# A change to a kernel

A Trainium2 kernel in Tile for eight cores. Each change is traced through the code before it is run; then its result is given, and at the end why.

## The reference

~~~python
import jax, jax.numpy as jnp
from jax import lax
import numpy as np
D_MODEL = 2048
BATCH = 1
SEQ = 256
DEPTH = 1
N_MEM = 256
EPS = 1e-5
D_MIX = D_MODEL
D_A = D_MIX // 2
D_B = D_MIX - D_A
CHUNK = 128
A_GROUPS = 8
A_GROUP_DIM = D_A // A_GROUPS
HEAD_DIM = 64
B_Q_HEADS = D_B // HEAD_DIM
B_KV_HEADS = 2
B_GROUP = B_Q_HEADS // B_KV_HEADS
WINDOW = 128
BLOCK = 128
X_HEADS = 4
X_HEAD_DIM = D_MODEL // X_HEADS
D_FF = 5632
IN_COLS = 2 * D_A + D_B + 2 * B_KV_HEADS * HEAD_DIM
NEG = -1e30
kernel_name = "hybrid_sgu_swa_sink_macaron_layer"
def rmsnorm(x, g):
    xf = x.astype(jnp.float32)
    y = xf * lax.rsqrt(jnp.mean(xf * xf, axis=-1, keepdims=True) + EPS)
    return (y * g.astype(jnp.float32)).astype(x.dtype)
def swiglu(x, w_gate, w_up, w_down):
    return (jax.nn.silu(x @ w_gate) * (x @ w_up)) @ w_down
def spatial_gating(z_uv, g_v, w_s, b_s):
    b, s, _ = z_uv.shape
    z = jax.nn.gelu(z_uv, approximate=False)
    u, v = z[..., :D_A], z[..., D_A:]
    v = rmsnorm(v, g_v)
    v = v.reshape(b, s // CHUNK, CHUNK, A_GROUPS, A_GROUP_DIM)
    causal = jnp.tril(jnp.ones((CHUNK, CHUNK), dtype=bool))
    ws = jnp.where(causal[None], w_s, jnp.zeros_like(w_s))
    sv = jnp.einsum('gts,bnsgc->bntgc', ws, v) + jnp.transpose(b_s)[None, None, :, :, None]
    return u * sv.reshape(b, s, D_A)
def window_attention_sinks(q, k, v, sinks):
    b, s, _ = q.shape
    nb = s // BLOCK
    q = q.reshape(b, nb, BLOCK, B_KV_HEADS, B_GROUP, HEAD_DIM)
    k = k.reshape(b, nb, BLOCK, B_KV_HEADS, HEAD_DIM)
    v = v.reshape(b, nb, BLOCK, B_KV_HEADS, HEAD_DIM)
    pad = ((0, 0), (1, 0), (0, 0), (0, 0), (0, 0))
    kk = jnp.concatenate([jnp.pad(k, pad)[:, :-1], k], axis=2)
    vv = jnp.concatenate([jnp.pad(v, pad)[:, :-1], v], axis=2)
    scores = jnp.einsum('bnqkgd,bnskd->bnkgqs', q, kk,
                        preferred_element_type=jnp.float32) * (HEAD_DIM ** -0.5)
    qpos = jnp.arange(BLOCK)[:, None] + BLOCK
    kpos = jnp.arange(2 * BLOCK)[None, :]
    diff = qpos - kpos
    band = (diff >= 0) & (diff < WINDOW)
    first = (jnp.arange(nb)[:, None, None] == 0) & (kpos[None] < BLOCK)
    mask = band[None] & ~first
    scores = jnp.where(mask[None, :, None, None], scores, NEG)
    sink = jnp.broadcast_to(
        sinks.astype(jnp.float32).reshape(1, 1, B_KV_HEADS, B_GROUP, 1, 1),
        scores.shape[:-1] + (1,))
    probs = jax.nn.softmax(jnp.concatenate([scores, sink], axis=-1), axis=-1)[..., :-1]
    out = jnp.einsum('bnkgqs,bnskd->bnqkgd', probs.astype(vv.dtype), vv)
    return out.reshape(b, s, D_B)
def cross_attention(hn, memn, w_q, w_kv, w_o):
    b, s, _ = hn.shape
    m = memn.shape[1]
    q = (hn @ w_q).reshape(b, s, X_HEADS, X_HEAD_DIM)
    kv = memn @ w_kv
    k = kv[..., :D_MODEL].reshape(b, m, X_HEADS, X_HEAD_DIM)
    v = kv[..., D_MODEL:].reshape(b, m, X_HEADS, X_HEAD_DIM)
    scores = jnp.einsum('bshd,bmhd->bhsm', q, k,
                        preferred_element_type=jnp.float32) * (X_HEAD_DIM ** -0.5)
    probs = jax.nn.softmax(scores, axis=-1).astype(v.dtype)
    out = jnp.einsum('bhsm,bmhd->bshd', probs, v).reshape(b, s, D_MODEL)
    return out @ w_o
def setup_float32(seed: int = 0) -> dict:
    key = jax.random.key(0)
    ks = jax.random.split(key, 32)
    L, D, F = DEPTH, D_MODEL, D_FF
    def nrm(k, shape, scale):
        return jax.random.normal(k, shape, dtype=jnp.float32) * scale
    def gain(k, shape):
        return 1.0 + 0.05 * jax.random.normal(k, shape, dtype=jnp.float32)
    return {
        "x": nrm(ks[0], (BATCH, SEQ, D), 1.0),
        "mem": nrm(ks[1], (BATCH, N_MEM, D), 1.0),
        "g_ffn1": gain(ks[2], (L, D)),
        "w1_gate": nrm(ks[3], (L, D, F), D ** -0.5),
        "w1_up": nrm(ks[4], (L, D, F), D ** -0.5),
        "w1_down": nrm(ks[5], (L, F, D), F ** -0.5),
        "g_mix": gain(ks[6], (L, D)),
        "w_in": nrm(ks[7], (L, D, IN_COLS), D ** -0.5),
        "g_v": gain(ks[8], (L, D_A)),
        "w_s": nrm(ks[9], (L, A_GROUPS, CHUNK, CHUNK), 0.5 * CHUNK ** -0.5),
        "b_s": 1.0 + 0.1 * jax.random.normal(ks[10], (L, A_GROUPS, CHUNK), dtype=jnp.float32),
        "sinks": nrm(ks[11], (L, B_Q_HEADS), 0.5),
        "g_a_out": gain(ks[12], (L, D_A)),
        "g_b_out": gain(ks[13], (L, D_B)),
        "w_out": nrm(ks[14], (L, D_MIX, D), D_MIX ** -0.5),
        "g_x": gain(ks[15], (L, D)),
        "g_mem": gain(ks[16], (L, D)),
        "w_xq": nrm(ks[17], (L, D, D), D ** -0.5),
        "w_xkv": nrm(ks[18], (L, D, 2 * D), D ** -0.5),
        "w_xo": nrm(ks[19], (L, D, D), D ** -0.5),
        "g_ffn2": gain(ks[20], (L, D)),
        "w2_gate": nrm(ks[21], (L, D, F), D ** -0.5),
        "w2_up": nrm(ks[22], (L, D, F), D ** -0.5),
        "w2_down": nrm(ks[23], (L, F, D), F ** -0.5),
        "g_final": gain(ks[24], (D,)),
    }
def reference_float32(x, mem, g_ffn1, w1_gate, w1_up, w1_down, g_mix, w_in, g_v, w_s, b_s,
              sinks, g_a_out, g_b_out, w_out, g_x, g_mem, w_xq, w_xkv, w_xo,
              g_ffn2, w2_gate, w2_up, w2_down, g_final):
    o_q = 2 * D_A
    o_k = o_q + D_B
    o_v = o_k + B_KV_HEADS * HEAD_DIM
    h = x
    for l in range(DEPTH):
        h = h + 0.5 * swiglu(rmsnorm(h, g_ffn1[l]), w1_gate[l], w1_up[l], w1_down[l])
        z = rmsnorm(h, g_mix[l]) @ w_in[l]
        y_a = spatial_gating(z[..., :o_q], g_v[l], w_s[l], b_s[l])
        y_b = window_attention_sinks(z[..., o_q:o_k], z[..., o_k:o_v], z[..., o_v:], sinks[l])
        y = jnp.concatenate([rmsnorm(y_a, g_a_out[l]), rmsnorm(y_b, g_b_out[l])], axis=-1)
        h = h + y @ w_out[l]
        h = h + cross_attention(rmsnorm(h, g_x[l]), rmsnorm(mem, g_mem[l]),
                                w_xq[l], w_xkv[l], w_xo[l])
        h = h + 0.5 * swiglu(rmsnorm(h, g_ffn2[l]), w2_gate[l], w2_up[l], w2_down[l])
    return rmsnorm(h, g_final)
_drawn_inputs = setup_float32
def setup_float32(seed=0):
    import zlib
    import numpy as np
    out = dict(_drawn_inputs(seed))
    spreads = {}
    factors = {'g_v': 7.448, 'sinks': 4.316, 'g_x': 8.0, 'g_mem': 8.0, 'g_ffn2': 3.952}
    for name, (base, spread) in spreads.items():
        noise = np.random.default_rng([zlib.crc32(name.encode()), seed]).standard_normal(out[name].shape)
        drawn = base * np.exp(spread * noise) if base else spread * noise
        out[name] = __import__('jax').numpy.asarray(drawn.astype(out[name].dtype))
    for name, factor in factors.items():
        out[name] = (out[name] * factor).astype(out[name].dtype)
    return out
def setup_inputs():
    return {k: jnp.asarray(v).astype(jnp.bfloat16) for k, v in setup_float32(0).items()}
def reference(**inputs):
    out = reference_float32(**{k: v.astype(jnp.float32) for k, v in inputs.items()})
    return jax.tree.map(lambda v: v.astype(jnp.bfloat16), out)
~~~

## The kernel

This version passes the check below. Parts that the changes do not touch are left out, as marked.

~~~python
import ml_dtypes
import numpy as np
import concourse.tile as tile
import concourse.bass as bass
from concourse import mybir
from concourse.masks import make_identity
BF = mybir.dt.bfloat16
FP = mybir.dt.float16
F32 = mybir.dt.float32
C8 = ("core_a", "core_b", "hbm")
C4 = ("core_a", "core_b")
AF = mybir.ActivationFunctionType
# ... lines 13 to 34 left out
class K:
    def __init__(self, tc, ins, outs):
        self.tc, self.nc, self.ins, self.out = tc, tc.nc, ins, outs[0]
    def ps(self, shape, dt=F32, name="bank"):
        return self.pp.tile(shape, dt, tag="b", name=name)
    def wload(self, out, in_):
        d = self.nc.sync.dma_start(out=out, in_=in_)
        q = self.wq
        if len(q) >= self.depth:
            self.tc.add_manual_dep(
                d.ins, q[-self.depth].ins.name,
                mybir.DependencyInfo(mybir.DependencyClass.Sync, mybir.DependencyReason.DATA),
                reason="queue depth")
        q.append(d)
        if self.gate is not None:
            self.tc.add_manual_dep(
                d.ins, self.gate.ins.name,
                mybir.DependencyInfo(mybir.DependencyClass.Sync, mybir.DependencyReason.DATA),
                reason="paced load")
            self.gate = None
        return d
# ... lines 56 to 64 left out
    def diag(self, col, n, name):
        d = self.tmp.tile([128, n, 128], F32, tag="diag", name=name)
        for i in range(n):
            self.nc.vector.tensor_scalar(out=d[:, i], in0=self.identF, scalar1=col[:, i:i + 1], scalar2=None, op0=ALU.mult)
        return d
    def bcast(self, d, n, out):
        p = self.ps([128, n * 128])
        self.nc.tensor.matmul(p[:], self.onesF[:], d[:].rearrange("p a b -> p (a b)"), start=True, stop=True)
        self.nc.vector.tensor_copy(out, p[:])
    def send(self, out, in_, pat="R p f -> S p R f", rearrange=False):
        cc = self.cc
        s = cc.sems[self.nsem]
        self.nsem += 1
        kw = {"rearrange": pat} if rearrange else {"repeat": pat}
        inc = cc.remote_dma_broadcast_einops(out, in_, remote_sem=s, **kw)
        return (s, inc, out)
    def recv(self, tok):
        s, inc, out = tok
        self.cc.wait_inc(s, inc, acquire=[out])
    FT = (320, 448, 576, 0, 128, 256)
    def load_gu(self, w, gate, up):
# ... lines 86 to 88 left out
        for a, b in ks:
            self.wload(w[:, a:b, 1024:1408], g[:, a:b, 320:704])
            self.wload(w[:, a:b, 576:1024], u[:, a:b, 256:704])
        for a, b in ks:
            self.wload(w[:, a:b, 256:576], g[:, a:b, 0:320])
            self.wload(w[:, a:b, 0:256], u[:, a:b, 0:256])
    def gu_cols(self, j, x):
        f = self.FT[j]
# ... lines 97 to 107 stand in the diff
        nc.vector.tensor_tensor(out=t[0:rows], in0=gate, in1=rsb[0:rows], op=ALU.mult)
        s = tmp.tile([128, 256], F32, tag="gs", name="gs")
        nc.scalar.activation(s[0:rows], t[0:rows], AF.Silu)
        u = tmp.tile([128, 256], F32, tag="gup", name="gup")
        upr = rsb[128 - rows:128]
        nc.vector.tensor_tensor(out=u[0:rows], in0=up, in1=upr, op=ALU.mult)
        nc.vector.tensor_tensor(out=dst, in0=s[0:rows], in1=u[0:rows], op=ALU.mult)
    def gate_up(self, w, rhs, korder, rsb_fn, split, mid=None, done=None, order=(0, 1), late=None):
        nc = self.nc
        rsb = None
        for pos, c in enumerate(order):
            njs = (3, 2)[c]
            banks = [self.ps([128, 2, 256], name="gu") for _ in range(njs)]
            tail = self.ps([128, 256], name="gut") if c == 1 else None
            def mm(j, ki):
                k = korder[ki]
# ... lines 124 to 130 stand in the diff
            for ki in range(split):
                for j in range(njs):
                    mm(j, ki)
                if tail is not None:
                    mmt(ki)
                if pos == 0 and ki == 3 and mid is not None:
                    mid()
            if rsb is None:
                rsb = rsb_fn()
            elif late is not None:
                late()
            for j in range(njs):
                for ki in range(split, 16):
                    mm(j, ki)
                a = self.acts.tile([128, 256], FP, tag="act%d" % (3 * c + j), name="act")
                self.act_piece(banks[j][:, 0], banks[j][:, 1], 128, rsb, a[:])
                done(3 * c + j, a)
            if tail is not None:
                for ki in range(split, 16):
                    mmt(ki)
                a = self.acts.tile([64, 256], FP, tag="act5", name="act")
                self.act_piece(tail[0:64], tail[64:128], 64, rsb, a[:])
                done(5, a)
# ... lines 154 to 160 left out
    def fill(self, ns):
        while ns > 0 and self.fillers:
            try:
                ns -= next(self.fillers[0])
            except StopIteration:
                self.fillers.pop(0)
    def build(self):
        tc, nc, ins = self.tc, self.nc, self.ins
# ... lines 169 to 175 stand in the diff
        mm, V, S, P = nc.tensor.matmul, nc.vector, nc.scalar, nc.gpsimd
        W1 = big.tile([128, 16, 1408], BF, tag="gu", name="W1")
        WD1 = big.tile([128, 5, 2048], BF, tag="wd", name="WD1")
        WD1t = big.tile([64, 2048], BF, tag="wdt", name="WD1t")
        xT = big.tile([128, 16, 256], FP, tag="t8a", name="xT")
        xn = big.tile([128, 2, 2048], BF, tag="t8b", name="xn")
        win_t = big.tile([128, 16, 576], BF, tag="win", name="win_t")
        self.actall = [rb.tile([128, 8, 256], FP, name="actall%d" % j) for j in range(6)]
        H0 = [rb.tile([128, 8, 256], FP, name="H0%d" % i) for i in range(2)]
        H1 = [rb.tile([128, 8, 256], FP, name="H1%d" % i) for i in range(2)]
        ssma = rb.tile([128, 8, 2], F32, name="ssma")
        ss1a = [rb.tile([128, 8, 1], F32, name="ss1a%d" % i) for i in range(2)]
        ssva = [rb.tile([128, 8, 1], F32, name="ssva%d" % i) for i in range(2)]
        ssya = [rb.tile([128, 8, 2], F32, name="ssya%d" % i) for i in range(2)]
# ... lines 190 to 193 left out
        F, Pall = H0, H0[1][:, :, 0:256]
        Kall, Vall, parts, Mall = self.actall[2:4], self.actall[0:2], self.actall[0:2], self.actall[4:6]
# ... lines 196 to 201 left out
            nc.scalar.dma_start(out=xn[:, 1, c * 1024:(c + 1) * 1024], in_=x[128:256, c * 1024:(c + 1) * 1024])
        identF = sm.tile([128, 128], F32, name="identF")
        make_identity(nc, identF[:])
        identF = identF[:]
        self.identF = identF
        identB = sm.tile([128, 128], BF, name="identB")
# ... lines 208 to 213 stand in the diff
        P.memset(onesB[:], 1.0)
        self.nhalf = sm.tile([128, 4], F32, name="nhalf")
        P.memset(self.nhalf[:], -0.5)
        self.junk = sm.tile([128, 1], F32, name="junk")
        self.load_gu(W1, ins["w1_gate"], ins["w1_up"])
        mo = sm.tile([128, 2, 256], BF, name="mo")
        self.wload(mo[:], ins["mem"][0].rearrange("(h p) f -> p h f", p=128)[:, :, bass.ds(pid * 256, 256)])
        xo = sm.tile([128, 2, 256], BF, name="xo")
        self.wload(xo[:], x.rearrange("(h p) f -> p h f", p=128)[:, :, bass.ds(pid * 256, 256)])
        for r, n, nm in ((0, 2, "g_mem"), (2, 2, "g_mix"), (4, 2, "g_x"), (6, 2, "g_ffn2"), (8, 1, "g_v"), (9, 1, "g_a_out"), (10, 1, "g_b_out")):
            nc.gpsimd.dma_start(out=gsB[r:r + n], in_=ins[nm].rearrange("a (k p) -> (a k) p", p=128))
        wsn = sm.tile([128, 128], BF, name="wsn")
        nc.gpsimd.dma_start(out=wsn[:], in_=ins["w_s"][0, 0])
        bsb = sm.tile([128, 128], BF, name="bsb")
        nc.gpsimd.dma_start(out=bsb[:], in_=ins["b_s"][0].to_broadcast([128, 128]))
        gfb = sm.tile([128, 256], BF, name="gfb")
# ... lines 230 to 242 stand in the diff
        V.tensor_copy(gT[:, 0:16], gp[:])
        gmem, gmix, gx, gf2 = gT[:, 16:18], gT[:, 18:20], gT[:, 20:22], gT[:, 22:24]
        gv, ga, gb = gT[:, 24:25], gT[:, 25:26], gT[:, 26:27]
        def transposes(k0, on_act):
            p = self.ps([128, 4, 256], BF, name="tp")
            for kk in range(4):
                for h in range(2):
                    nc.tensor.transpose(p[:, kk, h * 128:(h + 1) * 128], xn[:, h, (k0 + kk) * 128:(k0 + kk + 1) * 128], identB[:])
            if not on_act:
                V.tensor_tensor(out=xT[:, k0:k0 + 4], in0=p[:], in1=gT[:, k0:k0 + 4].unsqueeze(2).to_broadcast([128, 4, 256]), op=ALU.mult)
            else:
                for kk in range(4):
                    S.activation(xT[:, k0 + kk], p[:, kk], AF.Copy, scale=gT[:, k0 + kk:k0 + kk + 1])
# ... lines 256 to 262 stand in the diff
        st = {}
        def mid1():
            for h in range(2):
                j1 = sm.tile([128, 2048], BF, tag="hgx", name="j1")
                S.activation(j1[:], xn[:, h], AF.Square, accum_out=ssx[:, h:h + 1])
            st["d"] = self.diag(self.rs_col(ssx[:], 2, 1.0 / 2048, "rsx"), 2, "dx")
        mp = sm.tile([128, 2, 256], FP, tag="qT", name="mp")
        def rsb1():
            self.bcast(st["d"], 2, rs1b[:])
            return rs1b
        def prep():
# ... lines 274 to 279 stand in the diff
                    nc.tensor.transpose(mop[:, j, h * 128:(h + 1) * 128], mo[:, h, j * 128:(j + 1) * 128], identB[:])
            for j in range(2):
                V.tensor_scalar(out=mp[:, j], in0=mop[:, j], scalar1=gmem[:, j:j + 1], scalar2=None, op0=ALU.mult)
            ssm = sm.tile([128, 2], F32, name="ssm")
            for h in range(2):
# ... lines 285 to 295 stand in the diff
            for g in range(2):
                V.tensor_copy(maskS[:, g, 0:256], tab[:, 0:256])
                V.tensor_scalar(out=maskS[:, g, 256:257], in0=sinkb[:, g:g + 1], scalar1=8.0, scalar2=None, op0=ALU.mult)
        with tc.collective(replica_groups=G, shared_outs=[t[:] for t in shared], sems=44) as cc:
            self.cc = cc
            acts = {}
            self.gate_up(W1, lambda k: xT[:, k], list(range(16)), rsb1, 8, mid1, acts.__setitem__, (0, 1), prep)
            self.depth = 3
            kvraw = big.tile([128, 16, 256], BF, tag="t8b", name="kvraw")
            for a in range(0, 16, 8):
                self.wload(kvraw[:, a:a + 8], win[:, a:a + 8, 3072:3328])
            for dst, i in ((128, 1), (0, 0), (320, 2)):
                for a in range(0, 16, 8):
# ... lines 309 to 351 stand in the diff
            down(0)
            V.tensor_copy(win_t[:, :, 256:320], kvraw[:, :, bass.ds((pidv // 4) * 64 + 128, 64)])
# ... lines 354 to 364 stand in the diff
            gu_ = [sm.tile([128, 128], FP, name="gu%d" % h) for h in range(2)]
            gvn = [sm.tile([128, 128], F32, name="gvn%d" % h) for h in range(2)]
            yg = [sm.tile([128, 2, 128], FP, tag="hg", bufs=4, name="yg") for _ in range(2)]
            D = [dict(), dict()]
            def win_v(h):
# ... lines 370 to 376 stand in the diff
                c = (0, 320, 448)[i]
                for k in range(16):
                    mm(D[h]["z"][:, i], win_t[:, k, c:c + 128], H0[h][:, k // 2, (k % 2) * 128:(k % 2 + 1) * 128], start=k == 0, stop=k == 15)
            def rs1(h):
                self.recv(ts1[h])
                r = D[h]["r1"] = self.rs_sum(ss1a[h], 1, 2048, "r1%d" % h)
# ... lines 383 to 386 left out
            def evac_v(h):
                zv, r1 = D[h]["zv"], D[h]["r1"]
# ... lines 389 to 401 left out
                D[h]["sp"] = [self.ps([128, 257], name="sp") for _ in range(2)]
# ... lines 403 to 409 left out
            def softmax(h):
                n = 128 * (h + 1)
                sp = D[h]["sp"]
# ... lines 413 to 420 left out
            def expn(h):
                n = 128 * (h + 1)
                sp = D[h]["sp"]
                mx, den, pr, pn = D[h]["sm"]
                for g in range(2):
                    S.activation(pr[:, g, 0:n + 1], sp[g][:, 0:n + 1], AF.Exp, scale=0.125, bias=mx[:, g:g + 1], accum_out=den[:, g:g + 1])
                V.reciprocal(den[:], den[:])
                for g in range(2):
                    V.tensor_scalar(out=pn[:, g, 0:n], in0=pr[:, g, 0:n], scalar1=den[:, g:g + 1], scalar2=None, op0=ALU.mult)
                D[h]["pn"] = pn
# ... lines 431 to 438 left out
            def av(h):
# ... lines 440 to 445 left out
                sq = D[h]["sq"] = tmp.tile([128, 2, 128], BF, tag="sqy", bufs=2, name="sqy")
                S.activation(sq[:, 1], op[:], AF.Square)
            def gate1(h):
                self.recv(D[h]["tsv"])
                rv = self.rs_sum(ssva[h], 1, 1024, "rv%d" % h)
                vn = D[h]["vn"] = tmp.tile([128, 128], FP, tag="vn", bufs=2, name="vn")
                V.tensor_scalar(out=vn[:], in0=gvn[h][:], scalar1=rv[:, 0:1], scalar2=None, op0=ALU.mult)
# ... lines 453 to 460 left out
            def ysend(h):
                D[h]["ty"] = self.send(H1[h][:], yg[h][:].rearrange("p a b -> p (a b)"))
                sq = D[h]["sq"]
                S.activation(sq[:, 0], D[h]["ya"][:], AF.Square)
            def ssy(h):
                sp = self.ps([128, 2], name="ssyp")
# ... lines 467 to 472 left out
            def kv(i):
                if i == 2:
                    for t in st["tm"][0:2]:
                        self.recv(t)
                p = self.ps([128, 256], name="kvp")
                for k in range(16):
                    mm(p[:], wxkv[:, k, i * 128:(i + 1) * 128], Mall[k % 2][:, k // 2], start=k == 0, stop=k == 15)
                    yield 131
                V.tensor_tensor(out=kvs[:, i], in0=p[:], in1=rsmb[:], op=ALU.mult)
                if i < 2:
                    tK[i] = self.send(Kall[i][:], kvs[:, i])
                else:
                    tV[i - 2] = self.send(Vall[i - 2][:], kvs[:, i])
            def vw(hd):
                if hd == 0:
                    for i in range(2):
                        self.recv(tV[i])
                p = self.ps([128, 2, 256], name="vwp")
                for mt in range(2):
                    for d in range(4):
                        r, j = 2 * hd + d // 2, d % 2
# ... lines 494 to 511 stand in the diff
            mask_mm(0)
# ... lines 513 to 523 stand in the diff
            evac_v(1)
# ... lines 525 to 543 stand in the diff
            self.fill(600)
            av(1)
            ysend(1)
# ... lines 547 to 614 stand in the diff
            for i in range(2):
                self.recv(tK[i])
                nc.sync.dma_start(out=Kown[:, :, i], in_=Kall[i][:, bass.ds((pid // 2) * 2, 2), :])
            self.recv(tq)
            Hx = H0[0]
# ... lines 620 to 630 stand in the diff
            xs = self.ps([128, 256], name="xs")
            for m in range(4):
                mm(xs[:], qT[:, m], Kown[:, m // 2, m % 2], start=m == 0, stop=m == 3)
            self.recv(ts2)
            r2 = self.rs_sum(ss2a, 1, 2048, "r2")
# ... lines 636 to 638 left out
            V.tensor_reduce(out=mx2[:], in_=xs[:], axis=AX.X, op=ALU.max)
            nb2 = sm.tile([128, 1], F32, name="nb2")
            V.tensor_scalar(out=nb2[:], in0=mx2[:], scalar1=sc2[:, 0:1], scalar2=-1.0, op0=ALU.mult, op1=ALU.mult)
            pe2 = tmp.tile([128, 256], F32, tag="sc", name="pe2")
            dn2 = sm.tile([128, 1], F32, name="dn2")
# ... lines 644 to 650 stand in the diff
                nc.tensor.transpose(pp2[:, mt], pb2[:, mt * 128:(mt + 1) * 128], identH[:])
            pT2 = sm.tile([128, 256], FP, name="pT2")
# ... lines 653 to 701 stand in the diff
            for i, (j, a, w) in enumerate(steps[:cut]):
                if i % 8 == 0:
                    self.recv(toks[j])
                for h in range(2):
                    mm(dn[:, h], a[:, h * 128:(h + 1) * 128], w, start=i == 0 and h == 0, stop=False, skip_group_check=True)
# ... lines 707 to 709 left out
            for h in range(2):
                for i, (j, a, w) in enumerate(steps[cut:]):
                    mm(dn[:, h], a[:, h * 128:(h + 1) * 128], w, start=False, stop=i == 23, skip_group_check=True)
                h4 = tmp.tile([128, 256], F32, tag="h4", name="h4")
# ... lines 714 to 717 left out
                sq4 = tmp.tile([128, 256], BF, tag="sq4", name="sq4")
                S.activation(sq4[:], h4[:], AF.Square, accum_out=ssf[:])
                tf.append((self.send(F[h][:], pay[:]), self.send(ssfa[h][:], ssf[:])))
            for h in range(2):
                self.recv(tf[h][1])
                rf = self.rs_sum(ssfa[h], 1, 2048, "rf%d" % h)
                self.recv(tf[h][0])
# ... lines 725 to 747 stand in the diff
        return self.rs_col(s[:], n, 1.0 / width, name)
def kernel(tc, ins, outs):
    k = K(tc, ins, outs)
    with tc.sbuf_pool(name="big", bufs=1) as k.big, tc.sbuf_pool(name="sm", bufs=1) as k.sm, \
            tc.sbuf_pool(name="tmp", bufs=1) as k.tmp, tc.sbuf_pool(name="rb", bufs=1) as k.rb, \
# ... lines 753 to 756 left out
~~~

## The check

Each version is built for the chip and then run in the instruction-level simulator with its race detector on. The run must end, and the outputs must be finite and agree with the reference within bounds. A version can fail by a data race, a semaphore race, a deadlock, NaN or inf, wrong values, a read of memory that it has not written, or a refusal by the build. The simulator fills memory that was never written with NaN and refuses most reads of bytes that still belong to an earlier tile. Tile gives a tile its slot at its first write; tiles of one tag take their slots in the order in which the code first writes them, while other ready work may be reordered; a deadlock over slots is found when the kernel is built.

## Change 1, to the kernel above

~~~diff
--- before.py
+++ after.py
@@ -97,11 +97,13 @@
         if x == 0:
             return f + 256 if f < 320 else f + 704
         return f if f < 256 else f + 320
-    def load_down(self, wd, wdt, w):
+    def load_down(self, wd, wdt, w, order):
         v = w[0].rearrange("(r f) c -> f r c", r=8)
-        for j in range(5):
-            self.wload(wd[:, :, j, :], v[self.FT[j]:self.FT[j] + 128])
-        self.wload(wdt[:], v[256:320])
+        for j in order:
+            if j < 5:
+                self.wload(wd[:, :, j, :], v[self.FT[j]:self.FT[j] + 128])
+            else:
+                self.wload(wdt[:], v[256:320])
     def act_piece(self, gate, up, rows, rsb, dst):
         nc, tmp = self.nc, self.tmp
         t = tmp.tile([128, 256], F32, tag="gt", name="gt")
@@ -124,7 +126,9 @@
                 st, sp = ki == 0, ki == 15
                 for x in range(2):
                     f = self.gu_cols(3 * c + j, x)
-                    nc.tensor.matmul(banks[j][:, x], w[:, k, f:f + 128], rhs(k), start=st and x == 0, stop=sp, skip_group_check=True)
+                    i = nc.tensor.matmul(banks[j][:, x], w[:, k, f:f + 128], rhs(k), start=st and x == 0, stop=sp, skip_group_check=True)
+                    if ki == 0 and j == 0:
+                        self.first = i
             def mmt(ki):
                 k = korder[ki]
                 nc.tensor.matmul(tail[:], w[:, k, 512:640], rhs(k), start=ki == 0, stop=ki == 15)
@@ -169,7 +173,7 @@
         pid = nc.sync.partition_id()
         pidv = nc.vector.partition_id()
         self.wq, self.depth, self.nsem = [], 6, 0
-        self.fillers, self.gate = [], None
+        self.fillers, self.gate, self.warm = [], None, 24
         self.gu_groups = [(0, 2), (2, 4), (4, 8), (8, 12), (12, 16)]
         tab_d = nc.inline_tensor(_tables(), name="ktab")
         big, sm, tmp, rb = self.big, self.sm, self.tmp, self.rb
@@ -208,6 +212,8 @@
         V.tensor_copy(identB[:], identF)
         identH = sm.tile([128, 128], FP, name="identH")
         V.tensor_copy(identH[:], identF)
+        ident2 = sm.tile([128, 128], BF, name="ident2")
+        V.tensor_scalar(out=ident2[:], in0=identF, scalar1=2.0, scalar2=None, op0=ALU.mult)
         self.onesF = sm.tile([128, 128], F32, name="onesF")
         P.memset(self.onesF[:], 1.0)
         onesB = sm.tile([128, 1], BF, name="onesB")
@@ -230,13 +236,18 @@
         nc.gpsimd.dma_start(out=gfb[:], in_=ins["g_final"][:].unsqueeze(0).to_broadcast([128, 256]))
         sinkb = sm.tile([128, 2], BF, name="sinkb")
         nc.gpsimd.dma_start(out=sinkb[:], in_=ins["sinks"][:, :].to_broadcast([128, 2]))
-        tab = sm.tile([128, 384], BF, name="tab")
+        tab = sm.tile([128, 384], BF, tag="tab", name="tab")
         nc.gpsimd.dma_start(out=tab[:], in_=tab_d[:, :])
         wdv = ins["w1_down"][0]
         for j in range(5):
             self.wload(WD1[:, j], wdv[self.FT[j]:self.FT[j] + 128])
         self.wload(WD1t[:], wdv[256:320])
         win = ins["w_in"][0].rearrange("(k p) f -> p k f", p=128)
+        zero = sm.tile([128, 128], BF, tag="rsmb", name="zero")
+        V.memset(zero[:], 0.0)
+        wu = self.ps([128, 128], name="wu")
+        for _ in range(self.warm):
+            mm(wu[:], zero[:], zero[:], start=True, stop=True)
         gT = sm.tile([128, 27], F32, name="gT")
         gp = self.ps([128, 16], BF)
         nc.tensor.transpose(gp[:], gsA[:], identB[0:16, 0:16])
@@ -256,7 +267,6 @@
         for k0 in range(0, 16, 4):
             transposes(k0, (k0 // 4) % 2 == 1)
         rs1b = sm.tile([128, 256], F32, tag="rsb", name="rs1b")
-        h0 = sm.tile([128, 2, 256], F32, tag="hA", name="h0")
         wsT = sm.tile([128, 128], FP, name="wsT")
         maskS = sm.tile([128, 2, 257], BF, name="maskS")
         ssx = sm.tile([128, 2], F32, name="ssx")
@@ -274,6 +284,7 @@
             gp2 = self.ps([128, 11], BF)
             nc.tensor.transpose(gp2[:], gsB[:], identB[0:11, 0:11])
             V.tensor_copy(gT[:, 16:27], gp2[:])
+            V.tensor_scalar(out=gT[:, 18:20], in0=gT[:, 18:20], scalar1=0.5, scalar2=None, op0=ALU.mult)
             mop = self.ps([128, 2, 256], BF)
             for j in range(2):
                 for h in range(2):
@@ -285,11 +296,6 @@
                 j2 = tmp.tile([128, 256], BF, tag="sq4", name="j2")
                 S.activation(j2[:], mo[:, h], AF.Square, accum_out=ssm[:, h:h + 1])
             st["tm"] = [self.send(Mall[j][:], mp[:, j]) for j in range(2)] + [self.send(ssma[:], ssm[:])]
-            xop = self.ps([128, 2, 256], BF)
-            for j in range(2):
-                for h in range(2):
-                    nc.tensor.transpose(xop[:, j, h * 128:(h + 1) * 128], xo[:, h, j * 128:(j + 1) * 128], identB[:])
-            S.copy(h0[:], xop[:])
             wp = self.ps([128, 128], BF)
             nc.tensor.transpose(wp[:], wsn[:], identB[:])
             V.tensor_tensor(out=wsT[:], in0=wp[:], in1=tab[:, 256:384], op=ALU.mult)
@@ -309,43 +315,58 @@
                     self.wload(win_t[:, a:a + 8, dst:dst + 128], win[:, a:a + 8, bass.ds(pid * 128 + 1024 * i, 128)])
             wxkv = W1[:, :, 640:1152]
             xkv = ins["w_xkv"][0].rearrange("(k p) f -> p k f", p=128)
-            for i in (1, 0):
+            wout = big.tile([128, 16, 256], BF, tag="t8a", name="wout")
+            wxo = W1[:, :, 1152:1408]
+            def load_xkv(i):
                 for a in range(0, 16, 8):
                     self.wload(wxkv[:, a:a + 8, i * 256:(i + 1) * 256], xkv[:, a:a + 8, bass.ds(pid * 256 + 2048 * i, 256)])
+            def load_o(dst, nm):
+                for a in range(0, 16, 8):
+                    self.wload(dst[:, a:a + 8], ins[nm][0].rearrange("(k p) f -> p k f", p=128)[:, a:a + 8])
             h1 = sm.tile([128, 2, 256], F32, tag="hB", name="h1")
-            hg1 = [sm.tile([128, 256], FP, tag="hg", bufs=4, name="hg") for _ in range(2)]
+            hg1 = [sm.tile([128, 2, 128], FP, tag="hg", bufs=4, name="hg") for _ in range(2)]
             part = [sm.tile([128, 8, 256], FP, tag="hgx" if h else "part", name="part") for h in range(2)]
             t1, ts1, tpart = {}, {}, {}
-            def dmm(banks, h, m, k):
-                w = WD1t[:, m * 128:(m + 1) * 128] if k == 5 else WD1[:, k, m * 128:(m + 1) * 128]
+            def dmm(banks, h, b, k):
+                w = WD1t[:, b * 512:(b + 1) * 512] if k == 5 else WD1[:, k, b * 512:(b + 1) * 512]
                 a = acts[k][0:64] if k == 5 else acts[k]
-                mm(banks[m // 4][:, m % 4], w, a[:, h * 128:(h + 1) * 128], start=k == 0 and m % 4 == 0, stop=k == 5, skip_group_check=True)
+                mm(banks[b][:], a[:, h * 128:(h + 1) * 128], w, start=k == 0, stop=k == 5)
             def dsum(h):
-                sl = slice(h * 128, (h + 1) * 128)
                 self.recv(tpart[h])
-                dn = self.ps([128, 2, 128], name="dn")
+                T = self.ps([128, 2, 128], name="dnT")
+                for j in range(2):
+                    js = slice(j * 128, (j + 1) * 128)
+                    mm(T[:, j], xo[:, h, js], ident2[:], start=True, stop=False)
+                    for r in range(8):
+                        first = mm(T[:, j], parts[h][:, r, js], identH[:], start=False, stop=r == 7)
+                V.tensor_scalar(out=hg1[h][:, 0], in0=T[:, 0], scalar1=gmix[:, 0:1], scalar2=None, op0=ALU.mult)
+                S.activation(hg1[h][:, 1], T[:, 1], AF.Copy, scale=gmix[:, 1:2])
+                t1[h] = self.send(H0[h][:], hg1[h][:].rearrange("p a b -> p (a b)"))
+                N = self.ps([128, 256], name="dnN")
+                mm(N[:], ident2[:], xo[:, h], start=True, stop=False)
                 for r in range(8):
-                    mm(dn[:].rearrange("p a b -> p (a b)"), identH[:], parts[h][:, r], start=r == 0, stop=r == 7)
-                V.scalar_tensor_tensor(out=h1[:, :, sl], in0=dn[:], scalar=0.5, in1=h0[:, :, sl], op0=ALU.mult, op1=ALU.add)
-                t1[h] = self.scaled_send(h1, gmix, sl, hg1[h], H0[h][:, :, 0:256])
-                ts1[h] = self.ss_send(h1, sl, onesB, ss1a[h])
+                    mm(N[:], identH[:], parts[h][:, r], start=False, stop=r == 7)
+                sq = tmp.tile([128, 256], BF, tag="sq4", name="sq")
+                c = sm.tile([128, 1], F32, tag="ssc", bufs=2, name="ssc")
+                S.activation(sq[:], N[:], AF.Square, scale=0.5, accum_out=c[:])
+                ts1[h] = self.send(ss1a[h][:], c[:])
+                V.tensor_scalar(out=h1[:, h], in0=N[:], scalar1=0.5, scalar2=None, op0=ALU.mult)
+                return first
             def down(h, hook=None):
-                banks = [self.ps([128, 4, 128], name="dp") for _ in range(4)]
+                banks = [self.ps([128, 512], name="dp") for _ in range(4)]
                 for k in range(3):
-                    for m in range(16):
-                        dmm(banks, h, m, k)
+                    for b in range(4):
+                        dmm(banks, h, b, k)
                 if hook is not None:
                     hook(-1)
                 for b in range(4):
                     for k in range(3, 6):
-                        for m in range(4 * b, 4 * b + 4):
-                            dmm(banks, h, m, k)
-                    src = banks[b][:].rearrange("p a b -> p (a b)")
+                        dmm(banks, h, b, k)
                     dst = part[h][:, 2 * b:2 * b + 2].rearrange("p a b -> p (a b)")
                     if b % 2 == 0:
-                        S.copy(dst, src)
+                        S.copy(dst, banks[b][:])
                     else:
-                        V.tensor_copy(dst, src)
+                        V.tensor_copy(dst, banks[b][:])
                     if hook is not None:
                         hook(b)
                 tpart[h] = self.send(parts[h][:], part[h][:], "R p S f -> S p R f", True)
@@ -354,11 +375,15 @@
             for i in range(2):
                 V.tensor_copy(win_t[:, :, 448 + i * 64:512 + i * 64], kvraw[:, :, bass.ds((pidv // 4) * 64, 64)])
             self.preload(AF.Gelu)
+            self.recv(st["tm"][2])
+            dm = self.diag(self.rs_sum(ssma, 2, 2048, "rsm"), 2, "dm")
+            rsmb = sm.tile([128, 256], F32, tag="rsmb", name="rsmb")
             def hook1(b):
+                if b == -1:
+                    self.bcast(dm, 2, rsmb[:])
                 if b == 0:
                     dsum(0)
             down(1, hook1)
-            rsmb = sm.tile([128, 256], F32, name="rsmb")
             kvs = sm.tile([128, 4, 256], FP, name="kvs")
             zsb = [sm.tile([128, 3, 128], FP, name="zsb%d" % h) for h in range(2)]
             vs = [sm.tile([128, 64], FP, name="vs%d" % h) for h in range(2)]
@@ -370,7 +395,8 @@
                 self.recv(t1[h])
                 zv = D[h]["zv"] = self.ps([128, 192], name="zv")
                 for k in range(16):
-                    mm(zv[:], H0[h][:, k // 2, (k % 2) * 128:(k % 2 + 1) * 128], win_t[:, k, 128:320], start=k == 0, stop=k == 15)
+                    last = mm(zv[:], H0[h][:, k // 2, (k % 2) * 128:(k % 2 + 1) * 128], win_t[:, k, 128:320], start=k == 0, stop=k == 15)
+                return last
             def win_z(h, i):
                 if i == 0:
                     D[h]["z"] = self.ps([128, 3, 128], name="z")
@@ -494,18 +520,14 @@
                         mm(p[:, mt], Vall[j][:, r, mt * 128:(mt + 1) * 128], wxo[:, 2 * r + j], start=d == 0, stop=d == 3)
                         yield 131
                 S.copy(VW[:, 2 * hd:2 * hd + 2], p[:])
-            def mem_rs():
-                self.recv(st["tm"][2])
-                D[0]["dm"] = self.diag(self.rs_sum(ssma, 2, 2048, "rsm"), 2, "dm")
-            mem_rs()
-            self.bcast(D[0]["dm"], 2, rsmb[:])
             win_v(0)
             rs1(0)
             win_z(0, 0)
             rs1bc(0)
             evac_v(0)
             win_z(0, 1)
-            dsum(1)
+            self.gate = dsum(1)
+            load_xkv(1)
             evac_u(0)
             win_z(0, 2)
             evac_qk(0)
@@ -513,11 +535,14 @@
             scores(0)
             softmax(0)
             VW = big.tile([128, 8, 256], BF, tag="t8c", name="VW")
-            wxo = W1[:, :, 1152:1408]
-            self.fillers = [kv(i) for i in (2, 3, 0, 1)]
-            self.fill(1500)
+            self.fillers = [kv(i) for i in (2, 3)]
+            self.fill(1000)
             gate1(0)
-            win_v(1)
+            self.gate = win_v(1)
+            load_xkv(0)
+            load_o(wout, "w_out")
+            load_o(wxo, "w_xo")
+            self.fillers += [kv(i) for i in (0, 1)]
             rs1(1)
             win_z(1, 0)
             rs1bc(1)
@@ -525,19 +550,19 @@
             evac_u(1)
             win_z(1, 1)
             win_z(1, 2)
+            expn(0)
             evac_qk(1)
             mask_mm(1)
             gate2(0)
-            expn(0)
             self.fill(400)
             scores(1)
             ptrans(0)
             softmax(1)
-            gate1(1)
+            expn(1)
             self.fill(800)
             av(0)
             ysend(0)
-            expn(1)
+            gate1(1)
             self.fill(700)
             gate2(1)
             ptrans(1)
@@ -547,68 +572,57 @@
             ssy(0)
             self.fill(600)
             ssy(1)
-            wout = big.tile([128, 16, 256], BF, tag="t8a", name="wout")
             wxq = big.tile([128, 16, 512], BF, tag="wd", name="wxq")
             wxqv = ins["w_xq"][0].rearrange("(k p) f -> p k f", p=128)
-            for dst, nm in ((wout, "w_out"), (wxo, "w_xo")):
-                for a in range(0, 16, 8):
-                    self.wload(dst[:, a:a + 8], ins[nm][0].rearrange("(k p) f -> p k f", p=128)[:, a:a + 8])
-            for a in range(0, 16, 4):
-                self.wload(wxq[:, a:a + 4], wxqv[:, a:a + 4])
             W2 = W1
             w2g, w2u = [ins[n][0].rearrange("(k p) f -> p k f", p=128) for n in ("w2_gate", "w2_up")]
             gr = [(0, 4), (4, 8), (8, 12), (12, 16)]
             h2 = sm.tile([128, 2, 256], F32, tag="hA", name="h2")
+            h2h = sm.tile([128, 2, 256], FP, tag="hg3", name="h2h")
             hgx = sm.tile([128, 8, 256], FP, tag="hgx", name="hgx")
             ss2c = sm.tile([128, 8, 1], F32, name="ss2c")
             W = [dict(), dict()]
             self.fillers += [vw(i) for i in range(4)]
             def wo_mm(h):
                 self.recv(D[h]["ty"])
-                wp = W[h]["wp"] = self.ps([128, 4, 128], name="wp")
+                wp = W[h]["wp"] = self.ps([128, 2, 256], name="wp")
                 for ab in range(2):
-                    for m in range(2):
-                        for r in range(8):
-                            last = mm(wp[:, 2 * ab + m], wout[:, ab * 8 + r, m * 128:(m + 1) * 128], H1[h][:, r, ab * 128:(ab + 1) * 128], start=r == 0, stop=r == 7)
+                    for r in range(8):
+                        last = mm(wp[:, ab], H1[h][:, r, ab * 128:(ab + 1) * 128], wout[:, ab * 8 + r], start=r == 0, stop=r == 7)
                 return last
-            def wo_rs(h):
+            def wo_ev(h):
                 self.recv(D[h]["tsy"])
-                W[h]["d"] = self.diag(self.rs_sum(ssya[h], 2, 1024, "ry%d" % h), 2, "dy")
-            def wo_ev(h):
-                sl = slice(h * 128, (h + 1) * 128)
+                ry = self.rs_sum(ssya[h], 2, 1024, "ry%d" % h)
                 wp = W[h]["wp"]
-                ryb = tmp.tile([128, 2, 128], F32, tag="ryb", name="ryb")
-                self.bcast(W[h]["d"], 2, ryb[:].rearrange("p a b -> p (a b)"))
-                ua = tmp.tile([128, 2, 2, 128], F32, tag="sc", name="ua")
-                for ab in range(2):
-                    V.tensor_tensor(out=ua[:, ab], in0=wp[:, 2 * ab:2 * ab + 2], in1=ryb[:, ab].unsqueeze(1).to_broadcast([128, 2, 128]), op=ALU.mult)
-                V.tensor_tensor(out=ua[:, 0], in0=ua[:, 0], in1=ua[:, 1], op=ALU.add)
-                V.tensor_tensor(out=h2[:, :, sl], in0=ua[:, 0], in1=h1[:, :, sl], op=ALU.add)
+                t = tmp.tile([128, 256], F32, tag="h4", name="h2t")
+                V.scalar_tensor_tensor(out=t[:], in0=wp[:, 0], scalar=ry[:, 0:1], in1=h1[:, h], op0=ALU.mult, op1=ALU.add)
+                V.scalar_tensor_tensor(out=h2h[:, h], in0=wp[:, 1], scalar=ry[:, 1:2], in1=t[:], op0=ALU.mult, op1=ALU.add)
+                W[h]["t"], W[h]["ry"] = t, ry
+            def wo_tr(h):
+                hp = self.ps([128, 2, 128], FP, name="hp")
+                for j in range(2):
+                    nc.tensor.transpose(hp[:, j], h2h[:, h, j * 128:(j + 1) * 128], identH[:])
                 dst = hgx[:].rearrange("p (s two) f -> p s two f", two=2)[:, :, h]
-                for j in range(2):
-                    src = h2[:, j, sl].unsqueeze(1).to_broadcast([128, 4, 128])
-                    if j == 0:
-                        V.tensor_scalar(out=dst[:, :, 0:128], in0=src, scalar1=gx[:, 0:1], scalar2=None, op0=ALU.mult)
-                    else:
-                        S.activation(dst[:, :, 128:256], src, AF.Copy, scale=gx[:, 1:2])
+                V.tensor_scalar(out=dst[:, :, 0:128], in0=hp[:, 0].unsqueeze(1).to_broadcast([128, 4, 128]), scalar1=gx[:, 0:1], scalar2=None, op0=ALU.mult)
+                S.activation(dst[:, :, 128:256], hp[:, 1].unsqueeze(1).to_broadcast([128, 4, 128]), AF.Copy, scale=gx[:, 1:2])
             def wo_ss(h):
-                c = self.ss_col(h2, slice(h * 128, (h + 1) * 128), onesB)
+                V.scalar_tensor_tensor(out=h2[:, h], in0=W[h]["wp"][:, 1], scalar=W[h]["ry"][:, 1:2], in1=W[h]["t"][:], op0=ALU.mult, op1=ALU.add)
+                sq = tmp.tile([128, 256], BF, tag="sq4", name="sq")
+                c = sm.tile([128, 1], F32, tag="ssc", bufs=2, name="ssc")
+                S.activation(sq[:], h2h[:, h], AF.Square, accum_out=c[:])
                 V.tensor_copy(ss2c[:].rearrange("p (s two) f -> p s two f", two=2)[:, :, h, 0], c[:, 0:1].to_broadcast([128, 4]))
             wo_mm(0)
-            wo_rs(0)
-            self.fill(600)
             wo_ev(0)
             self.gate = wo_mm(1)
-            for a, b in gr:
-                self.wload(W2[:, a:b, 256:576], w2g[:, a:b, 0:320])
-                self.wload(W2[:, a:b, 0:256], w2u[:, a:b, 0:256])
-            wo_rs(1)
-            self.fill(600)
+            for a in range(0, 16, 4):
+                self.wload(wxq[:, a:a + 4], wxqv[:, a:a + 4])
+            wo_tr(0)
+            wo_ss(0)
             wo_ev(1)
-            self.fill(2800)
-            wo_ss(0)
+            self.fill(1500)
+            wo_tr(1)
+            tq = self.send(H0[0][:, :, 0:256], hgx[:], "R p S f -> S p R f", True)
             wo_ss(1)
-            tq = self.send(H0[0][:, :, 0:256], hgx[:], "R p S f -> S p R f", True)
             ts2 = self.send(ss2a[:], ss2c[:], "R p S f -> S p R f", True)
             self.fill(1e9)
             Kown = sm.tile([128, 2, 2, 256], FP, tag="part", name="Kown")
@@ -620,11 +634,12 @@
             qp = self.ps([128, 4, 128], name="qp")
             for m in range(4):
                 for k in range(16):
-                    last = mm(qp[:, m], wxq[:, k, m * 128:(m + 1) * 128], Hx[:, k // 2, (k % 2) * 128:(k % 2 + 1) * 128], start=k == 0, stop=k == 15)
-            self.gate = last
-            for a, b in gr:
-                self.wload(W2[:, a:b, 1024:1408], w2g[:, a:b, 320:704])
-                self.wload(W2[:, a:b, 576:1024], w2u[:, a:b, 256:704])
+                    q = mm(qp[:, m], wxq[:, k, m * 128:(m + 1) * 128], Hx[:, k // 2, (k % 2) * 128:(k % 2 + 1) * 128], start=k == 0, stop=k == 15)
+                if m == 0:
+                    self.gate = q
+                    for a, b in gr:
+                        self.wload(W2[:, a:b, 256:576], w2g[:, a:b, 0:320])
+                        self.wload(W2[:, a:b, 0:256], w2u[:, a:b, 0:256])
             qT = sm.tile([128, 4, 128], FP, tag="qT", name="qT")
             V.tensor_copy(qT[:, 0:2], qp[:, 0:2])
             S.copy(qT[:, 2:4], qp[:, 2:4])
@@ -644,7 +659,7 @@
             S.activation(pe2[:], xs[:], AF.Exp, scale=sc2[:, 0:1], bias=nb2[:, 0:1], accum_out=dn2[:])
             V.reciprocal(dn2[:], dn2[:])
             self.preload(AF.Silu)
-            pb2 = sm.tile([128, 256], FP, name="pb2")
+            pb2 = sm.tile([128, 256], FP, tag="pb2", name="pb2")
             V.tensor_scalar(out=pb2[:], in0=pe2[:], scalar1=dn2[:, 0:1], scalar2=None, op0=ALU.mult)
             pp2 = self.ps([128, 2, 128], FP, name="pp2")
             for mt in range(2):
@@ -653,49 +668,58 @@
             V.tensor_copy(pT2[:], pp2[:].rearrange("p a b -> p (a b)"))
             tP = self.send(Pall, pT2[:])
             self.recv(tP)
-            cp = self.ps([128, 2, 256], name="cp")
-            Pv = Pall.rearrange("p (h two) (m t) -> p h two m t", two=2, m=2)
-            h3 = sm.tile([128, 2, 256], F32, tag="hB", name="h3")
-            hg3 = [sm.tile([128, 256], FP, tag="hg3", bufs=2, name="hg3") for _ in range(2)]
-            t3 = []
-            for m in range(2):
-                n = 0
-                for hd in range(4):
-                    for mt in range(2):
-                        mm(cp[:, m], VW[:, 2 * hd + mt, m * 128:(m + 1) * 128], Pv[:, hd, :, mt], start=n == 0, stop=n == 7)
-                        n += 1
-                V.tensor_tensor(out=h3[:, m], in0=cp[:, m], in1=h2[:, m], op=ALU.add)
-                V.tensor_scalar(out=hg3[m][:], in0=h3[:, m], scalar1=gf2[:, m:m + 1], scalar2=None, op0=ALU.mult)
+            h3h = sm.tile([128, 2, 256], FP, tag="pb2", name="h3h")
+            h3n = sm.tile([128, 2, 256], F32, tag="hB", name="h3n")
+            hg3 = [sm.tile([128, 256], FP, tag="hg", bufs=4, name="hg3") for _ in range(2)]
+            cps, t3 = [], []
+            def cp_mm(m):
+                cp = self.ps([128, 2, 128], name="cp")
+                cps.append(cp)
+                for h in range(2):
+                    for n in range(8):
+                        hd, mt = n // 2, n % 2
+                        mm(cp[:, h], Pall[:, 2 * hd + h, mt * 128:(mt + 1) * 128], VW[:, n, m * 128:(m + 1) * 128], start=n == 0, stop=n == 7)
+                V.tensor_tensor(out=h3h[:, :, m * 128:(m + 1) * 128], in0=cp[:], in1=h2[:, :, m * 128:(m + 1) * 128], op=ALU.add)
+            def cp_tr(m):
+                hp = self.ps([128, 2, 128], FP, name="hp3")
+                for h in range(2):
+                    nc.tensor.transpose(hp[:, h], h3h[:, h, m * 128:(m + 1) * 128], identH[:])
+                V.tensor_scalar(out=hg3[m][:], in0=hp[:].rearrange("p a b -> p (a b)"), scalar1=gf2[:, m:m + 1], scalar2=None, op0=ALU.mult)
                 t3.append(self.send(H1[m][:], hg3[m][:]))
+            cp_mm(0)
+            cp_mm(1)
+            cp_tr(0)
+            cp_tr(1)
             ss3 = sm.tile([128, 2], F32, name="ss3")
             for h in range(2):
-                c = self.ss_col(h3, slice(h * 128, (h + 1) * 128), onesB)
-                V.tensor_copy(ss3[:, h:h + 1], c[:, 0:1])
+                sq = tmp.tile([128, 256], BF, tag="sq4", name="sq")
+                S.activation(sq[:], h3h[:, h], AF.Square, accum_out=ss3[:, h:h + 1])
             ts3 = self.send(ss3a[:], ss3[:])
-            h3p = self.ps([128, 2, 256], name="h3p")
-            for h in range(2):
-                for j in range(2):
-                    nc.tensor.transpose(h3p[:, h, j * 128:(j + 1) * 128], h3[:, j, h * 128:(h + 1) * 128], identF)
-            h3n = sm.tile([128, 2, 256], F32, tag="hA", name="h3n")
-            S.copy(h3n[:], h3p[:])
+            for m in range(2):
+                ms = slice(m * 128, (m + 1) * 128)
+                V.tensor_tensor(out=h3n[:, :, ms], in0=cps[m][:], in1=h2[:, :, ms], op=ALU.add)
             WD2 = big.tile([128, 8, 5, 256], BF, tag="win", name="WD2")
             WD2t = big.tile([64, 8, 256], BF, tag="wdt", name="WD2t")
-            self.load_down(WD2, WD2t, ins["w2_down"])
             for m in range(2):
                 self.recv(t3[m])
             rs3b = sm.tile([128, 256], F32, tag="rsb", name="rs3b")
             def mid3():
+                self.gate = self.first
+                for a, b in gr:
+                    self.wload(W2[:, a:b, 1024:1408], w2g[:, a:b, 320:704])
+                    self.wload(W2[:, a:b, 576:1024], w2u[:, a:b, 256:704])
+                self.load_down(WD2, WD2t, ins["w2_down"], order)
                 self.recv(ts3)
                 st["d3"] = self.diag(self.rs_sum(ss3a, 2, 2048, "r3"), 2, "d3")
             def rsb3():
                 self.bcast(st["d3"], 2, rs3b[:])
                 return rs3b
+            order = (3, 4, 5, 0, 1, 2)
             ko = [2 * r for r in range(8)] + [2 * r + 1 for r in range(8)]
             toks = {}
             def act_send(j, a):
                 toks[j] = self.send(self.actall[j][0:64] if j == 5 else self.actall[j][:], a[:])
             self.gate_up(W2, lambda k: H1[k % 2][:, k // 2], ko, rsb3, 8, mid3, act_send, (1, 0))
-            order = (3, 4, 5, 0, 1, 2)
             cut = 24
             steps = list(self.down_steps(WD2, WD2t, order))
             dn = self.ps([128, 2, 256], name="dn")
@@ -725,23 +749,6 @@
                 ob = big.tile([128, 8, 256], BF, tag="t8b" if h == 0 else "t8c", name="ob")
                 V.tensor_scalar(out=ob[:], in0=F[h][:, :, 0:256], scalar1=rf[:, 0:1], scalar2=None, op0=ALU.mult)
                 (nc.sync if h == 0 else nc.scalar).dma_start(out=self.out[0, h * 128:(h + 1) * 128, :], in_=ob[:].rearrange("p a b -> p (a b)"))
-    def scaled_send(self, h, g, sl, hg, dst):
-        for j in range(2):
-            self.nc.vector.tensor_scalar(out=hg[:, j * 128:(j + 1) * 128], in0=h[:, j, sl], scalar1=g[:, j:j + 1], scalar2=None, op0=ALU.mult)
-        return self.send(dst, hg[:])
-    def ss_col(self, h, sl, onesB):
-        nc = self.nc
-        sq = self.tmp.tile([128, 2, 128], BF, tag="sq", name="sq")
-        nc.scalar.activation(sq[:], h[:, :, sl], AF.Square)
-        p = self.ps([128, 1], name="ssp")
-        for j in range(2):
-            nc.tensor.matmul(p[:], sq[:, j], onesB[:], start=j == 0, stop=j == 1)
-        return p
-    def ss_send(self, h, sl, onesB, dst):
-        p = self.ss_col(h, sl, onesB)
-        c = self.sm.tile([128, 1], F32, tag="ssc", bufs=2, name="ssc")
-        self.nc.vector.tensor_copy(c[:], p[:])
-        return self.send(dst[:], c[:])
     def rs_sum(self, ssall, n, width, name):
         s = self.sm.tile([128, n], F32, name=name + "_s")
         self.nc.vector.tensor_reduce(out=s[:], in_=ssall[:].rearrange("p r n -> p n r"), axis=AX.X, op=ALU.add)
~~~

### Trace

1. The hunks in order.
- `load_down` takes `order` and issues its loads in that order.
- `gate_up.mm` stores `self.first`.
- `self.warm = 24`; new tiles `ident2` and `zero` (tag "rsmb"), bank `wu`; `tab` gets a tag.
- `h0` and its transposes go; `gT[:, 18:20]` is halved.
- `load_xkv`/`load_o` are split, and `wout` is declared early. `dmm` and `dsum` are turned so that tokens lie on partitions, with banks `T` and `N`.
- The `rsmb` broadcast moves into `hook1(-1)`; `win_v` returns its last matmul.
- The w_xkv, w_out and w_xo loads are gated later; `expn` and `gate1` move.
- `wo_*` is rewritten with `h2h` (tag "hg3"), tag "h4" and tag "ssc".
- W2 columns 0:576 load after `qp` m=0.
- The `cp` part is rewritten with `h3h` (tag "pb2"), `h3n` (tag "hB") and `hg3` (tag "hg").
- W2 columns 576:1408 and w2_down load inside `mid3`; helper methods go.

2. Warm-up. `V.memset(zero[:], 0.0)` writes all 128x128 values before 24 matmuls read them, each with start and stop set, into `wu`, which nobody reads. `rsmb` (1024 bytes per partition) shares the slot and is first written in `hook1(-1)`, long after those reads. No wait runs the other way, so this closes.

3. `dsum` values. Does the doubled residual match? `ident2` is 2I, so T = 2x + sum of parts, transposed: `mm(T[:, j], xo[:, h, js], ident2[:])` gives out[f, tok]. The true h1 is x + 0.5·sum = T/2. `hg1` uses `gmix`, a slice of `gT[:, 18:20]`, halved in `prep`, which runs inside the first `gate_up` and before any `dsum`. N is squared with `scale=0.5`, and h1 = 0.5·N. The numbers agree.

4. Banks in `dsum`. T[:, 0] finishes its 9 matmuls (r = 0..7 after the x term) before T[:, 1] sets start. The Trainium skill's PSUM page says a first matmul clears the written bits of the whole bank, not the data, so the finished half survives. N has its own bank.

5. `down`. Bank b is [128 tokens, 512 features]: 2 KiB, one bank. For k=5 both operands have 64 partitions. b=0 fills `part[h][:, 0:2]` and b=3 fills `[:, 6:8]`; slot r holds features 256r onward, which is what the exchange needs. Four banks, plus one for `bcast`, then T and N after bank 0 is copied, fit eight.

6. Remote reuse of `parts`. `Vall` is `actall[0:2]`, the same memory as `parts`. `t1[h]` now leaves before the N matmuls re-read parts. Can a peer's V send land during that read? The first `fill(1000)` runs about 8 of the 16 steps of `kv(2)`, short of its send. Before the next fill, `rs1(1)` receives `ts1[1]`, and `ts1` derives from N, hence after its reads. The send of `kv(2)` lies beyond that wait. Closed by `self.recv(ts1[h])`.

7. `wo_*`. `t` of tag "h4" is read by `wo_ss(0)` before `wo_ev(1)` writes the next one, so the single slot turns over. `scalar_tensor_tensor` reads one PSUM tensor, one SBUF tensor and a [128,1] scalar, which is legal for VectorE. `h2h` half h is complete before `wo_tr(h)` transposes FP into an FP bank, as transposes require. `wxq` reuses WD1's slot after `down(1)`.

8. `cp` part. The two `cp` banks and the two `hp3` banks coexist. `h3h` takes the slot of `pb2`, last read by the `pp2` transposes, before `tP`. `h3n` takes the slot of `h1`, last read in `wo_ev(1)`. `hg3` takes the third and fourth turns of tag "hg" after `hg1` and `yg`, with four slots. All close.

9. `mid3`: who writes W2 columns 576:1408 before they are read? `gate_up(W2, ..., 8, mid3, act_send, (1, 0))` takes c=1 first, so j=3, 4 and the tail. j=3 has f=0: `gu_cols` gives 256 for the gate and 0 for up. j=4 gives 384 and 128. Those lie in 0:576, loaded around `qp`. The tail reads `w[:, k, 512:640]`: 512:576 is gate 256:320, but 576:640 is up 256:320, written by `self.wload(W2[:, a:b, 576:1024], w2u[:, a:b, 256:704])`.

10. The order around that load. In the split loop each trip does `mm`, then `mmt(ki)`, then `if pos == 0 and ki == 3 and mid is not None: mid()`. With `ko` = 0, 2, 4, 6, ..., trips ki=0, 1, 2, 3 run `mmt` for k=0, 2, 4, 6 before `mid3` issues the load. Could another line write 576:640 with w2_up earlier? The qp-time loads fill only 256:576 and 0:256; `wxkv` is 640:1152 and `wxo` is 1152:1408. So 576:640 still holds what `load_gu(W1, ...)` put there: w1_up columns 256:320.

11. What that read yields. W2 is the same tile as W1, so the bytes are written and owned, and no memory check objects. Tile sees the later load as a write after these reads and makes it wait for them; the reads get no dependency on it. `self.gate = self.first` only delays the load further. From ki=4 (k=8) to ki=15 (k=15), `mmt` reads the new weights. Thus `tail[64:128]` sums four k chunks of w1_up and twelve of w2_up.

12. Size of the error. `act_piece(tail[0:64], tail[64:128], ...)` uses that sum as up for 64 of each core's 704 hidden units. A quarter of the contraction comes from an unrelated matrix, giving an error near 0.7 of the up value's spread in about 9 percent of units, or about 0.2 of the second FFN's output. `g_ffn2` is enlarged by 3.952, so that FFN weighs heavily in the final norm. All values stay finite.

13. Deadlock there? The load waits for ki≤3 matmuls already issued; later matmuls wait for the load. `order` is bound before `gate_up` calls `mid3`. There is no cycle on the printed lines. The bodies of `softmax` and `ptrans` are left out, so the `expn` moves cannot be fully traced.

14. Weighing: the stale tail columns occur on every schedule and every core, raise no memory error, and reach the output. The forecast is finite but wrong values; a fault in the unprinted attention lines is only possible.

Verdict before the run: it gives wrong values (chance of passing: 4 in 100).

### Result

The version gave wrong values.

~~~text
AssertionError: relative error 1.194629e-01 > 2e-2
assert 0.1194629209574221 < 0.02
~~~

## Trying a fix

Steps 9 to 12 found this: `mmt` reads stale `w1_up` in columns 576:640 for k = 0, 2, 4, 6, consistent with relative error 0.119 against the bound 2e-2. Those columns, outside `wxkv` and `wxo`, can load beside `qp`; `mid3` keeps 640:1408.

~~~diff
--- before.py
+++ after.py
@@ -641,4 +641,5 @@
                         self.wload(W2[:, a:b, 256:576], w2g[:, a:b, 0:320])
                         self.wload(W2[:, a:b, 0:256], w2u[:, a:b, 0:256])
+                        self.wload(W2[:, a:b, 576:640], w2u[:, a:b, 256:320])
             qT = sm.tile([128, 4, 128], FP, tag="qT", name="qT")
             V.tensor_copy(qT[:, 0:2], qp[:, 0:2])
@@ -708,5 +709,5 @@
                 for a, b in gr:
                     self.wload(W2[:, a:b, 1024:1408], w2g[:, a:b, 320:704])
-                    self.wload(W2[:, a:b, 576:1024], w2u[:, a:b, 256:704])
+                    self.wload(W2[:, a:b, 640:1024], w2u[:, a:b, 320:704])
                 self.load_down(WD2, WD2t, ins["w2_down"], order)
                 self.recv(ts3)
~~~

The tail now reads columns written by an earlier load, so Tile makes its matmuls wait for it. The two pieces of `w2_up`, 256:320 and 320:704, together fill 576:1024 exactly. Four more loads join the queue, no tile grows, and the new columns overlap neither `wxkv` nor `wxo`. The remaining risk is a second value fault hidden under the first, perhaps in the attention moves, or a numeric margin. Chance of passing: 93 in 100.

The patched version passed the check.

The run confirms that the patched version passes; it was not run on a chip. The patch cures the fault: the tail's first matmuls now follow a load of their up columns. It gives up deferring 64 `w2_up` columns to `mid3` and adds four narrow loads. Pass 0 otherwise reads gate and up columns below 576, and pass 1 starts its up reads at 640, so no other place needs mending. The run tested both edits together.

## Why change 1 failed

The deciding rule is Tile's dependency order: a read gets what was written before it in program order. A write issued later waits for that read, and the read does not wait for the write. Before the change, all the W2 loads preceded `gate_up`, so the early `mmt` calls were protected. A chip would compute the same wrong sums, since the program order itself is wrong; not run there.

The trace in hindsight. The forecast was right, by the real cause: steps 9 to 11 decided it, and the counts of four and twelve chunks hold.

Step 1 is false in "The w_xkv, w_out and w_xo loads are gated later": the w_out and w_xo loads moved earlier, from after `ssy(1)` to right after `win_v(1)`.

Step 6 is false in "Closed by `self.recv(ts1[h])`": the wait holds later accesses of `ss1a`, so the order that it gives the send of `kv(2)` here runs through the `rs_sum` read.

Step 8 is false in "third and fourth turns": two `hg1` and two `yg` come first, so `hg3` takes the fifth and sixth.

Step 5's bank count rests on left-out pool lines. The patched version keeps these lines, so the check found no fault there.

To carry over. When weight loads into a reused tile are moved into a callback inside the matmul loop, list every column range read before the callback, tail slices included, and check which load last wrote each one.
